# A change to a kernel

A Trainium2 kernel in Tile. Each change is traced through the code before it is run; then its result is given, and at the end why.

## The inputs

From the reference program:

~~~python
D_MODEL = 1024
BATCH = 1
SEQ = 2048
DEPTH = 1
N_META = 16
GRID_W = 64
Q_BLOCK = 128
ROPE_THETA = 10000.0
MLA_HEADS = 4
Q_LORA = 256
KV_LORA = 128
NOPE_DIM = 128
ROPE_DIM = 64
V_DIM = 128
QK_DIM = NOPE_DIM + ROPE_DIM
GQA_HEADS = 4
GQA_KV_HEADS = 2
GQA_DIM = 128
AXIAL_HALF = GQA_DIM // 2
MLA_WIDTH = MLA_HEADS * V_DIM
GQA_WIDTH = GQA_HEADS * GQA_DIM
MIX_WIDTH = MLA_WIDTH + GQA_WIDTH
IN_SPLITS = (Q_LORA, KV_LORA, ROPE_DIM, GQA_HEADS * GQA_DIM, GQA_KV_HEADS * GQA_DIM, GQA_KV_HEADS * GQA_DIM)
IN_COLS = sum(IN_SPLITS)
IN_OFFSETS = tuple(int(o) for o in np.cumsum(IN_SPLITS)[:-1])
N_EXPERTS = 32
TOP_K = 4
D_FF = D_MODEL
SWIGLU_LIMIT = 7.0
SWIGLU_ALPHA = 1.702
RMS_EPS = 1e-6
LN_EPS = 1e-5
DEEPNORM_ALPHA = (2.0 * DEPTH) ** 0.25
DEEPNORM_BETA = (8.0 * DEPTH) ** -0.25
kernel_name = 'hymba_mla_axialgqa_moe_deepnorm_encoder'
_drawn_inputs = setup_inputs
def setup_inputs(seed: int = 0) -> dict:
    key = jax.random.key(seed)
    ks = jax.random.split(key, 28)
    f32 = jnp.float32
    def nrm(k, shape, scale):
        return jax.random.normal(k, shape, f32) * scale
    def gain(k, shape):
        return 1.0 + 0.05 * jax.random.normal(k, shape, f32)
    Dp = DEPTH
    return {
        'x': jax.random.normal(ks[0], (BATCH, SEQ, D_MODEL), f32),
        'meta_tokens': nrm(ks[1], (N_META, D_MODEL), 1.0),
        'ln_emb_g': gain(ks[2], (D_MODEL,)),
        'ln_emb_b': nrm(ks[3], (D_MODEL,), 0.02),
        'w_in': nrm(ks[4], (Dp, D_MODEL, IN_COLS), D_MODEL ** -0.5),
        'g_q_a': gain(ks[5], (Dp, Q_LORA)),
        'w_q_b': nrm(ks[6], (Dp, Q_LORA, MLA_HEADS * QK_DIM), Q_LORA ** -0.5),
        'g_kv_a': gain(ks[7], (Dp, KV_LORA)),
        'w_kv_b': nrm(ks[8], (Dp, KV_LORA, MLA_HEADS * (NOPE_DIM + V_DIM)), KV_LORA ** -0.5),
        'g_q_gqa': gain(ks[9], (Dp, GQA_DIM)),
        'g_k_gqa': gain(ks[10], (Dp, GQA_DIM)),
        'g_o_mla': gain(ks[11], (Dp, MLA_WIDTH)),
        'g_o_gqa': gain(ks[12], (Dp, GQA_WIDTH)),
        'w_o': nrm(ks[13], (Dp, MIX_WIDTH, D_MODEL), DEEPNORM_BETA * MIX_WIDTH ** -0.5),
        'ln1_g': gain(ks[14], (Dp, D_MODEL)),
        'ln1_b': nrm(ks[15], (Dp, D_MODEL), 0.02),
        'w_router': nrm(ks[16], (Dp, D_MODEL, N_EXPERTS), D_MODEL ** -0.5),
        'b_router': nrm(ks[17], (Dp, N_EXPERTS), 0.01),
        'w_gate_up': nrm(ks[18], (Dp, N_EXPERTS, D_MODEL, 2 * D_FF), D_MODEL ** -0.5),
        'b_gate_up': nrm(ks[19], (Dp, N_EXPERTS, 2 * D_FF), 0.02),
        'w_down': nrm(ks[20], (Dp, N_EXPERTS, D_FF, D_MODEL), DEEPNORM_BETA * D_FF ** -0.5),
        'b_down': nrm(ks[21], (Dp, N_EXPERTS, D_MODEL), 0.02),
        'ln2_g': gain(ks[22], (Dp, D_MODEL)),
        'ln2_b': nrm(ks[23], (Dp, D_MODEL), 0.02),
    }
def setup_inputs(seed=0):
    import zlib
    import numpy as np
    out = dict(_drawn_inputs(seed))
    spreads = {}
    factors = {'b_router': 3.597, 'b_gate_up': 8.0, 'b_down': 6.418, 'ln2_b': 2.913}
    for name, (base, spread) in spreads.items():
        noise = np.random.default_rng([zlib.crc32(name.encode()), seed]).standard_normal(out[name].shape)
        drawn = base * np.exp(spread * noise) if base else spread * noise
        out[name] = __import__('jax').numpy.asarray(drawn.astype(out[name].dtype))
    for name, factor in factors.items():
        out[name] = (out[name] * factor).astype(out[name].dtype)
    return out
~~~

## The kernel

This version passes the check below. Parts that the changes do not touch are left out, as marked.

~~~python
import math
from contextlib import ExitStack
from functools import partial
from itertools import cycle
import numpy as np
import concourse.bass as bass
import concourse.tile as tile
from concourse import mybir
from concourse.bass import ds
from concourse.masks import make_identity
from concourse._compat import with_exitstack
F32 = mybir.dt.float32
# ... lines 13 to 17 left out
OP = mybir.AluOpType
# ... lines 19 to 21 left out
D = 1024
S = 2048
NM = 16
L = S + NM
NB = S // 128
# ... lines 27 to 30 left out
ALPHA = 2.0 ** 0.25
RMS_EPS = 1e-6
LN_EPS = 1e-5
LIMIT = 7.0
SW_ALPHA = 1.702
GATE_MAX = LIMIT / (1.0 + math.exp(-SW_ALPHA * LIMIT))
RAWS, AHEAD_HI, AHEAD_LO = 4, 3, 2
MLA_SCALE = 192.0 ** -0.5
GQA_SCALE = 128.0 ** -0.5
SAFE = 60.0
TS = S + 128
OB = 256
CAPS = [512, 476, 444, 424, 376, 348, 332, 316, 316, 312, 312, 304, 300, 300, 292, 284,
# ... lines 44 to 52 stand in the diff
        inv = np.power(10000.0, e).astype(np.float32)
        a = (pos.astype(np.float32)[:, None] * inv[None, :]).astype(np.float64)
        return np.cos(a).astype(np.float32), np.sin(a).astype(np.float32)
    pos = np.concatenate([np.arange(NM, L), np.arange(NM)])
    row = np.concatenate([np.repeat(np.arange(S // 64), 64), np.full(NM, -1)])
    col = np.concatenate([np.tile(np.arange(64), S // 64), np.arange(NM)])
    c1, s1 = cs(pos, 64)
    cr, sr = cs(row, 64)
    cc, sc = cs(col, 64)
# ... lines 62 to 69 left out
def setup(k, tc, ctx):
    nc = tc.nc
    k.tc, k.nc = tc, nc
    k.const = ctx.enter_context(tc.tile_pool(name="const", bufs=1))
# ... lines 74 to 88 left out
    k.ms_d = [d(f"ms{i}", [1, S]) for i in range(H)]
# ... lines 90 to 93 left out
    k.acc_d = d("acc_d", [S + 128, D])
    k.tbl_d = [d(f"tbl{i}", [NE * TS, 2]) for i in range(4)]
    k.ms = k.const.tile([128, NB // 4, 2, 4], F32, name="ms")
    k.flag = k.const.tile([1, 1], I32, name="flag")
    k.gshift = k.const.tile([128, 1], F32, name="gshift")
def split(k, hi, lo, src):
    k.nc.scalar.copy(hi, src)
    k.nc.vector.tensor_sub(lo, src, hi)
def rsqrt(k, *args):
    for _ in rsqrt_steps(k, *args):
        pass
def rsqrt_steps(k, pool, r, v, n, eps, name):
# ... lines 106 to 109 left out
    nc.vector.tensor_scalar(w, v, 1.0 / n, eps, op0=OP.mult, op1=OP.add)
    nc.scalar.activation(y, w, AF.Sqrt)
    yield
# ... lines 113 to 115 left out
    nc.vector.tensor_scalar(w, w, -0.5, 1.5, op0=OP.mult, op1=OP.add)
    nc.vector.tensor_mul(r, r, w)
def ln_stats(k, pool, src, P, name):
# ... lines 119 to 122 left out
    mv = pool.tile([128, 16], F32, name=name + "mv")
    nc.vector.bn_aggr(mv[:P, 0:2], st[:P].rearrange("p a b -> p (a b)"))
    rsqrt(k, pool, mv[:P, 2:3], mv[:P, 1:2], 1, LN_EPS, name + "rs")
    nc.vector.scalar_tensor_tensor(mv[:P, 3:4], mv[:P, 0:1], -1.0, mv[:P, 2:3], op0=OP.mult, op1=OP.mult)
    return mv
# ... lines 128 to 132 left out
def phase1(k, a):
    tc, nc = k.tc, k.nc
    with ExitStack() as ctx:
        wp = ctx.enter_context(tc.tile_pool(name="p1w", bufs=1))
        sb = ctx.enter_context(tc.tile_pool(name="p1s", bufs=2))
        ps = ctx.enter_context(tc.tile_pool(name="p1p", bufs=2, space=PSUM))
# ... lines 139 to 152 left out
        def raw(n):
            name, shape, dtype, bufs = next(spare)
# ... lines 155 to 163 left out
        def scaled(hi, lo, src, g):
            nc.scalar.activation(hi, src, AF.Copy, scale=g)
            nc.vector.scalar_tensor_tensor(lo, src, g, hi, op0=OP.mult, op1=OP.subtract)
        def load_b():
            qb = []
            for t in range(2):
                qb.append(sb.tile([128, 3, 256], F32R, name=("gh", "gl")[t]).rearrange("p a b -> p (a b)").bitcast(F32))
                nc.sync.dma_start(qb[t], a.w_q_b[0, t * 128:(t + 1) * 128, :])
            kv = []
            for t in range(2):
                kv.append(sb.tile([128, 2, 256], (F32, F32R)[t], name=("ev", "sqt")[t]).rearrange("p a b -> p (a b)").bitcast(F32))
# ... lines 175 to 184 left out
        rn = wp.tile([128, 2, H * (NB + 1)], F32, name="rn")
        nc.vector.memset(rn, 0.0)
        nn = wp.tile([1, 2, H * (NB // 2 + 1)], F32, name="nn")
# ... lines 188 to 190 left out
        def load(b):
            B_ = B()
            B_.b, B_.meta, B_.z = b, b == NB, {}
            B_.P, B_.t0 = (NM if B_.meta else 128), b * 128
            B_.x = sb.tile([128, D], F32, name="xt", bufs=3)
            nc.sync.dma_start(B_.x[:B_.P], a.meta_tokens if B_.meta else a.x[0, B_.t0:B_.t0 + 128, :])
            return B_
# ... lines 198 to 200 left out
        def norm(B_):
            P, x = B_.P, B_.x
            mv = ln_stats(k, sb, x, P, "l0")
            nc.scalar.activation(x[:P], x[:P], AF.Identity, bias=mv[:P, 3:4], scale=mv[:P, 2:3])
            nc.vector.tensor_mul(x[:P], x[:P], lng[:P])
            for n in range(2):
                ns = slice(n * 512, n * 512 + 512)
# ... lines 208 to 220 left out
        def z(B_, c):
            if c in B_.z:
                return B_.z.pop(c)
# ... lines 224 to 231 left out
        def rot(B_, dst, src, mla, nh):
# ... lines 233 to 239 left out
            mv, m2v = [t[:P, :nh * w].rearrange("p (h w) -> p h w", w=w) for t in (m, m2)]
# ... lines 241 to 243 left out
            nc.vector.tensor_mul(mv, src, cosb[:, None, :].to_broadcast([P, nh, w]))
# ... lines 245 to 248 left out
            for d_ in dst:
                nc.vector.tensor_add(d_, mv, m2v)
        def low(B_):
# ... lines 252 to 265 left out
            nc.scalar.copy(kp[:P], pz[:P, 384:448])
# ... lines 267 to 281 left out
        def gqa_q(B_):
# ... lines 283 to 291 left out
            for i in range(H):
                nc.vector.scalar_tensor_tensor(B_.tq[:P, i], pz[:P, i * 128:(i + 1) * 128], st[:P, 2 + i:3 + i],
                                               gqk[:P, 0], op0=OP.mult, op1=OP.mult)
            rot(B_, [B_.rt[:P, 0:4]], B_.tq[:P, 0:4], False, 4)
        def gqa_kv(B_):
# ... lines 297 to 301 left out
            nc.scalar.copy(vg[:P], pz[:P, 256:512])
            nc.sync.dma_start(k.vg_d[t0:t0 + P, :], vg[:P])
            rsqrt(k, sb, st[:P, 6:8], st[:P, 6:8], 128, RMS_EPS, "rs")
            for i in range(2):
                nc.vector.scalar_tensor_tensor(B_.tq[:P, 4 + i], pz[:P, i * 128:(i + 1) * 128], st[:P, 6 + i:7 + i],
                                               gqk[:P, 1], op0=OP.mult, op1=OP.mult)
            rot(B_, [B_.rt[:P, 4:6]], B_.tq[:P, 4:6], False, 2)
        def gqa_t(B_):
            P, t0 = B_.P, B_.t0
            rtt = sb.tile([128, 6, 128], F32, name="rtt", bufs=1)
            for lo_, hi_ in ((0, 4), (4, 6)):
# ... lines 313 to 317 left out
                nc.scalar.copy(rtt[:, lo_:hi_, :P], pt[:, :hi_ - lo_, :P])
            h0 = H if B_.meta else 0
            nc.sync.dma_start(k.g_d[:, h0:, t0:t0 + P], rtt[:, h0:, :P])
        def val(B_, G):
# ... lines 322 to 326 left out
            nc.scalar.copy(vm[:P], pv[:P])
# ... lines 328 to 335 left out
            nc.scalar.copy(qr[:P].rearrange("p h c -> p (h c)"), pr[:P, :256])
# ... lines 337 to 348 left out
        def pair(G, t0, meta):
# ... lines 350 to 358 left out
            for h in range(H):
# ... lines 360 to 366 left out
                if len(due) == 2:
                    norms(*due.pop(0))
                ev = sb.tile([128, 2, 256], F32, name="ev", bufs=2)
                if meta:
                    nc.scalar.copy(ev[:, 0, :n], pk[:, :n])
                else:
                    nc.scalar.copy(ev.rearrange("p a n -> p (a n)"), pk)
# ... lines 374 to 376 left out
                due.append((h, sqt))
# ... lines 378 to 380 left out
        blocks = {0: load(0)}
# ... lines 382 to 390 left out
        blocks[1] = load(1)
# ... lines 392 to 399 left out
        zf = sb.tile([128, 512], F32, name="vm", bufs=1)[:NB, :128]
# ... lines 401 to 418 left out
        for b in range(NB + 1):
# ... lines 420 to 425 left out
            if 0 < b < NB:
# ... lines 427 to 432 left out
            if b + 2 <= NB:
                blocks[b + 2] = load(b + 2)
# ... lines 435 to 440 left out
            if 0 < b < NB:
# ... lines 442 to 466 left out
        nc.vector.tensor_scalar(gm[:, 2:3], gm[:, 2:3], -(128.0 ** 0.5), SAFE, op0=OP.mult, op1=OP.add)
# ... lines 468 to 470 left out
def row_max(k, sb, ps, buf):
    tc, nc = k.tc, k.nc
    flag = nc.values_load(k.flag[0:1, 0:1], min_val=0, max_val=1)
    with tc.If(flag != 0):
        for h in range(H):
            part = {}
            for i, (nm, src, n) in enumerate((("k", k.kn_d[h], L), ("q", k.qn_d[h], S), ("kr", k.kr_d, L),
                                              ("qr", k.qr_d[h], S))):
                rows = 64 if "r" in nm else 128
# ... lines 480 to 505 left out
def attention(k, a, pre):
    tc, nc = k.tc, k.nc
    with ExitStack() as ctx:
        ld = ctx.enter_context(tc.tile_pool(name="ald", bufs=2))
        sb = ctx.enter_context(tc.tile_pool(name="asb", bufs=2))
        kv = ctx.enter_context(tc.tile_pool(name="akv", bufs=1))
        rp = ctx.enter_context(tc.tile_pool(name="arp", bufs=1))
        ps = ctx.enter_context(tc.tile_pool(name="aps", bufs=2, space=PSUM))
# ... lines 514 to 566 left out
        def load_q(u):
# ... lines 568 to 574 left out
            def rotated():
                raw = ld.tile([128, 512], F32, name="qraw")
                nc.sync.dma_start(raw, k.qr_d[u.h][:, sl])
                ms = sb.tile([65, 512], F32, name="ms")
# ... lines 579 to 641 left out
        def finish(u):
            z = ps.tile([128, 512], F32, name="z")
            rz = sb.tile([128, 512], F32, name="rz", bufs=1)
            if u.mla and u is not units[-1]:
                nc.tensor.matmul(z, ones_r, u.dh, start=True, stop=False)
                nc.tensor.matmul(z, ones_r, u.dl, start=False, stop=True)
                for c in range(4):
                    nc.vector.reciprocal(rz[:, c * 128:c * 128 + 128], z[:, c * 128:c * 128 + 128])
                    yield
            else:
                for c in range(4):
                    for i, d_ in enumerate((u.dh, u.dl)):
                        nc.tensor.matmul(z[:, 2 * c:2 * c + 2], d_[:, c * 128:(c + 1) * 128], ones_r[:, :2],
                                         start=i == 0, stop=i == 1)
                rt = sb.tile([128, 16], F32, name="rt")
                nc.vector.reciprocal(rt[:, :8], z[:, :8])
                yield
                zb = ps.tile([128, 512], F32, name="z")
                for c in range(4):
                    nc.tensor.transpose(zb[:, c * 128:(c + 1) * 128], rt[:, 2 * c:2 * c + 1].to_broadcast([128, 128]), k.ident)
                nc.scalar.copy(rz, zb)
                yield
            uo = sb.tile([128, 512], F32, name="uo", bufs=1)
            nc.vector.tensor_mul(uo, u.o, rz)
            row = (u.h if u.mla else H + u.h) * 128
            cs = slice(u.c * 512, u.c * 512 + 512)
            if u.h == 0:
                nc.scalar.activation(ssq[u.c], uo, AF.Square)
            else:
                nc.scalar.activation(rz, uo, AF.Square)
                (nc.vector if u.mla else nc.gpsimd).tensor_add(ssq[u.c], ssq[u.c], rz)
            nc.scalar.activation(uo, uo, AF.Copy, scale=go[:, row // 128:row // 128 + 1])
            nc.sync.dma_start(k.u_d[row:row + 128, cs], uo)
# ... lines 675 to 742 left out
        for _ in end:
# ... lines 744 to 783 left out
def project(k, a, pre):
# ... lines 785 to 794 left out
    k.r.bias = k.const.tile([128, 16, NE], F32, name="biasT")
# ... lines 796 to 799 left out
    with ExitStack() as ctx:
        wp = ctx.enter_context(tc.tile_pool(name="ow", bufs=1))
        sb = ctx.enter_context(tc.tile_pool(name="os", bufs=2))
        ps = ctx.enter_context(tc.tile_pool(name="op", bufs=2, space=PSUM))
# ... lines 804 to 848 left out
        before = wp.tile([128, 128], BF16, name="before")
        nc.vector.tensor_scalar(before, diff, 0.0, None, op0=OP.is_gt)
# ... lines 851 to 854 left out
        ln = {}
        for n, src in (("g", a.ln1_g), ("b", a.ln1_b)):
            ln[n] = pre.pool.tile([128, D], F32, name="wor", bufs=2)
# ... lines 858 to 866 left out
        bdr = sb.tile([128, D], F32, name="at")
# ... lines 868 to 871 left out
            zero = sb.tile([128, D], F32, name="at")
# ... lines 873 to 880 left out
        class P:
            def rows(self, t):
# ... lines 883 to 894 left out
        def add(x, g):
            t, n, grp = g // 4, g // 2 % 2, g % 2
            ns = slice(n * 512, n * 512 + 512)
            if g == 0:
                x.r = sb.tile([128, 2, D], F32, name="r", bufs=3)
                x.st = sb.tile([128, 2, 2, 6], F32, name="l1st")
                x.mv = sb.tile([128, 2, 4], F32, name="l1mv")
# ... lines 902 to 909 left out
        def norm(x):
            root = rsqrt_steps(k, sb, x.mv[:, :x.nt, 2], x.mv[:, :x.nt, 1], 1, LN_EPS / ALPHA ** 2, "l1rs")
# ... lines 912 to 916 left out
            for t in range(x.nt):
                for ns in (slice(0, 512), slice(512, D)) if x.nt == 1 else (slice(0, D),):
                    nc.scalar.activation(x.r[:, t, ns], x.r[:, t, ns], AF.Identity, bias=x.mv[:, t, 3:4],
                                         scale=x.mv[:, t, 2:3])
# ... lines 921 to 988 left out
        def gates(x):
# ... lines 990 to 992 left out
            nc.vector.tensor_reduce(gt, ohg.rearrange("p t k e -> p t e k"), axis=AX.X, op=OP.add)
            x.g3 = sb.tile([128, 2, 3, NE], F32R, name="g3")[:, :x.nt]
            nc.scalar.copy(x.g3[:, :, 0:2], gt[:, :, None, :].to_broadcast([128, x.nt, 2, NE]))
# ... lines 996 to 1003 left out
        def enter(x):
# ... lines 1005 to 1007 left out
            nc.vector.tensor_reduce(lin, ps4, axis=AX.X, op=OP.add)
            li = lists[:, x.t0:x.t0 + x.nt]
            nc.vector.scalar_tensor_tensor(li, x.ixf, float(TS), lin, op0=OP.mult, op1=OP.add)
            if x.t0 + x.nt < NB:
# ... lines 1012 to 1018 left out
        def turn_g(x):
# ... lines 1020 to 1023 left out
            nc.scalar.copy(x.g3t[:, :x.nt], pg[:96, 0:x.nt])
        def base(x, t, queue=nc.sync):
            at = sb.tile([128, D], F32, name="at")
            for n in range(2):
                ns = slice(n * 512, n * 512 + 512)
                pb = ps.tile([128, 512], F32, name="pb")
                nc.tensor.matmul(pb, x.g3t[:, t], bd[:, ns], start=True, stop=True)
                nc.vector.scalar_tensor_tensor(at[:, ns], x.r[:, t, ns], ALPHA, pb, op0=OP.mult, op1=OP.add)
            queue.dma_start(k.acc_d[x.rows(t), :], at)
        def order(x):
# ... lines 1034 to 1045 left out
            nc.vector.scalar_tensor_tensor(e, cr, k.r.n, lower, op0=OP.is_equal, op1=OP.mult)
            nc.vector.tensor_add(g, g, e)
            nc.vector.tensor_reduce(rank, g, axis=AX.X, op=OP.add)
# ... lines 1049 to 1052 left out
            nc.vector.tensor_scalar(k.r.off, pe[:1, 0:NE], float(TS), None, op0=OP.mult)
        groups = [(i, 2) for i in range(0, NB - 2, 2)] + [(NB - 2, 1), (NB - 1, 1)]
        xs = []
        u, raw = u0, pre.load_u(1)
        z = None
        for p, (t0, nt) in enumerate(groups):
# ... lines 1059 to 1061 left out
            y = xs[-1] if xs else None
            xs.append(x)
            if p == len(groups) - 1:
                break
            more = t0 + 2 < NB and (t0 + nt) % 2 == 0
            last = norm(y) if y else iter(())
            mix(x, 0)
            if p == 0:
                mix(x, 2)
                mix(x, 4)
                squares(k, ps.tile([128, 512], F32, name="pb"), pre.ssq, NB // 4 - 1, True)
            else:
                add(y, 4 * y.nt - 1)
            next(last, None)
# ... lines 1076 to 1080 left out
            next(last, None)
            if more:
                nu[2](1)
                u, h = nu, pre.load_h(sb, t0 // 2 + 1, "ht")
                if t0 + 4 < NB:
                    raw = pre.load_u(t0 // 2 + 2)
            next(last, None)
            if z:
                base(z, 0)
            if p == 0:
                add(x, 0)
                add(x, 2)
                mix(x, 3)
            mix(x, 1)
            if p:
                add(x, 0)
            add(x, 1)
            next(last, None)
# ... lines 1099 to 1111 left out
            if p:
                add(x, 2)
            if nt > 1:
                add(x, 3)
# ... lines 1116 to 1118 left out
            if nt > 1:
                mix(x, 5)
                add(x, 4)
# ... lines 1122 to 1126 left out
            if nt > 1:
                mix(x, 6)
                add(x, 5)
# ... lines 1130 to 1134 left out
            if nt > 1:
                mix(x, 7)
                add(x, 6)
# ... lines 1138 to 1140 left out
        add(y, 3)
        next(rest)
        mix(x, 1)
        for _ in rest:
            pass
        add(x, 0)
        add(x, 1)
        base(z, 0)
        base(z, 1)
        with tc.manual_schedule():
# ... lines 1151 to 1154 left out
            add(x, 2)
# ... lines 1156 to 1158 left out
            add(x, 3)
            next(rest)
            next(rest)
            choose(y)
            place(y)
            for _ in rest:
# ... lines 1165 to 1180 left out
            order(x)
# ... lines 1182 to 1184 left out
def experts(k, a, out):
    tc, nc = k.tc, k.nc
    with ExitStack() as ctx:
        wp = ctx.enter_context(tc.tile_pool(name="ew", bufs=1))
        sb = ctx.enter_context(tc.tile_pool(name="es", bufs=2))
        ps = ctx.enter_context(tc.tile_pool(name="ep", bufs=2, space=PSUM))
# ... lines 1191 to 1194 left out
        def biases():
# ... lines 1196 to 1201 left out
            yield
            nc.scalar.copy(k.r.bias.rearrange("p m r -> p (m r)"), pbias)
        def leftover():
# ... lines 1205 to 1207 left out
            nc.vector.tensor_reduce(cc[:, 2:3], e, axis=AX.X, op=OP.add)
            nc.vector.tensor_sub(cc[:, 3:4], k.r.n, cc[:, 2:3])
            jr = wp.tile([NE, S // OB], F32, name="jr")
            nc.vector.tensor_scalar(jr, irow[:, :S // OB], float(OB), cc[:, 3:4], op0=OP.mult, op1=OP.is_lt)
            nc.vector.tensor_reduce(cc[:, 4:5], jr, axis=AX.X, op=OP.add)
            yield
# ... lines 1214 to 1219 left out
            nc.vector.scalar_tensor_tensor(cc[:, 7:8], ecol, float(TS), cc[:, 2:3], op0=OP.mult, op1=OP.add)
            nc.vector.scalar_tensor_tensor(cc[:, 0:1], cc[:, 5:6], -float(OB), cc[:, 7:8], op0=OP.mult, op1=OP.add)
# ... lines 1222 to 1226 left out
            yield
# ... lines 1228 to 1231 left out
            nc.vector.scalar_tensor_tensor(k.r.io, irow[:1], float(OB), po[:1, 256:256 + MAXI], op0=OP.mult, op1=OP.add)
        def biases_more():
            bv = k.r.bias.rearrange("c (m t) r -> c m t r", t=2)
            nc.vector.tensor_scalar_mul(biasa, bv[:, :, 0], SW_ALPHA)
            nc.vector.tensor_scalar_add(bv[:, :, 1], bv[:, :, 1], 1.0)
        def rows_of_biases():
            raws = []
            for c in range(2):
                raws.append(sb.tile([128, D], F32, name=f"y{c}", bufs=1))
# ... lines 1241 to 1244 left out
            yield
            for c in range(2):
                cs = slice(c * D, c * D + D)
                nc.scalar.copy(bst[:64, cs], raws[c][:64])
                nc.vector.tensor_sub(bst[32:64, cs], raws[c][32:64], bst[32:64, cs])
        def load(j, c):
            raw = big(k.big, c)[:, :2048].rearrange("p (t n) -> p t n", t=8)
            w, o = (a.w_gate_up, c * 256) if c < 8 else (a.w_down, (c - 8) * 256)
            src = w[0, ds(j.e, 1), :, o:o + 256]
            nc.sync.dma_start(raw, src.rearrange("o (t p) n -> p (o t) n", p=128))
            return raw
        def parts(j, c, raw):
            hi = sb.tile([128, 8, 256], F32R, name="whi", bufs=AHEAD_HI + 1)
            h = hi
            if c < 8 and j.mode != "ts":
                h = hi.rearrange("p t (two c) -> p t two c", two=2)
                raw = raw.rearrange("p t (c two) -> p t two c", two=2)
            nc.scalar.copy(h, raw)
            yield
            lo = sb.tile([128, 8, 256], F32R, name="wlo", bufs=AHEAD_LO + 1)
            l = lo
            if c < 8 and j.mode != "ts":
                l = lo.rearrange("p t (two c) -> p t two c", two=2)
            nc.vector.tensor_sub(l, raw, h)
            yield hi, lo
# ... lines 1270 to 1275 left out
        def index(j):
# ... lines 1277 to 1284 left out
            if j.last:
# ... lines 1286 to 1291 left out
                nc.vector.tensor_scalar(free[:, :nb], j.gate[:, :nb, 0], 0.0, f[:, 1:2], op0=OP.is_equal, op1=OP.mult)
                nc.vector.tensor_add(j.gate[:, :nb, 1], j.gate[:, :nb, 1], free[:, :nb])
            nc.vector.tensor_scalar(free[:, :nb], j.gate[:, :nb, 0], 0.0, row, op0=OP.is_equal, op1=OP.mult)
            nc.vector.scalar_tensor_tensor(j.idx[:, :nb], j.gate[:, :nb, 0], -1.0, free[:, :nb], op0=OP.add, op1=OP.add)
            if j.mode == "ts":
                j.sel = sb.tile([64, 128], F32R, name="sel")
                nc.scalar.copy(j.sel, r2[:, j.r:j.r + 1].to_broadcast([64, 128]))
        def rows(j, i, xg=None):
            n = j.tb[i][1]
            if xg is None:
                xg = sb.tile([128, D], F32, name="xg")
            nc.gpsimd.indirect_dma_start(out=xg[:n], out_offset=None, in_=k.h1_d,
                                         in_offset=bass.IndirectOffsetOnAxis(ap=j.idx[:n, i:i + 1], axis=0))
            return xg
        def turns(j, names=("tr",)):
            n_, names = j.n, cycle(names)
            def one(i, g):
                if i == 0 and g == 0:
                    j.x = sb.tile([128, 8, 1024], F32R, name="x", bufs=1)
                if g == 0:
                    j.xg = j.early.pop(0) if j.early else rows(j, i)
                t0, n = j.tb[i]
                pt = ps.tile([128, 4, 128], F32, name=next(names))
                for q in range(4):
                    c = g * 4 + q
                    nc.tensor.transpose(pt[:, q, :n], j.xg[:n, c * 128:(c + 1) * 128], k.ident[:n, :n])
                gs = slice(g * 4, g * 4 + 4)
                split(k, j.x[:, gs, t0:t0 + n], j.x[:, gs, n_ + t0:n_ + t0 + n], pt[:, :, :n])
            return [lambda i=i, g=g: one(i, g) for i in range(len(j.tb)) for g in range(2)]
        def gated(s, g, l, src):
            nc.vector.tensor_scalar(l, l, 1.0 + LIMIT, 1.0 - LIMIT, op0=OP.min, op1=OP.max)
            if isinstance(src, tuple):
                nc.vector.scalar_tensor_tensor(g, src[0], src[1], s, op0=OP.add, op1=OP.mult)
            else:
                nc.vector.tensor_mul(g, src, s)
            nc.vector.scalar_tensor_tensor(g, g, GATE_MAX, l, op0=OP.min, op1=OP.mult)
        def temps(n, w):
            return [sb.tile([128, 512], F32, name=x)[:n, :w] for x in ("ga", "li", "si")]
        def up_ts(j, c, w):
# ... lines 1331 to 1338 left out
            def after():
                g, l, s = temps(n, 128)
                nc.scalar.activation(s, pz[:, 0::2], AF.Sigmoid, scale=SW_ALPHA)
                nc.scalar.activation(l, pz[:, 1::2], AF.Identity, bias=k.ones[:n, 0:1])
                gated(s, g, l, pz[:, 0::2])
                yield
                pt = ps.tile([128, 4, 128], F32, name="tr")
                nc.tensor.transpose(pt[:, 0, :n], g, k.ident[:n, :n])
                yield
                nc.scalar.copy(j.ah[:, c, :n], pt[:, 0, :n])
                yield
                nc.vector.tensor_sub(j.al[:, c, :n], pt[:, 0, :n], j.ah[:, c, :n])
                yield
            return after()
        def up_ws(j, f, w):
            n = j.n
            o = []
            for t in range(2):
                pz = ps.tile([128, 512], F32, name="gl"[t])
                cs = slice(t * 128, t * 128 + 128)
                for i in range(8):
                    wh = w[0][:, i, cs]
                    if j.mode == "w3":
# ... lines 1362 to 1367 left out
                o.append(pz)
            bg, bl, ba = j.bias[:, 2 * f:2 * f + 1], j.bias[:, 2 * f + 1:2 * f + 2], j.biasa[:, f:f + 1]
            def after():
                g, l, s = temps(128, n)
                if j.mode == "w3":
                    nc.scalar.activation(s, o[0][:, :n], AF.Sigmoid, scale=SW_ALPHA, bias=ba)
                    nc.scalar.activation(l, o[1][:, :n], AF.Identity, bias=bl)
                    yield
                    gated(s, g, l, (o[0][:, :n], bg))
                else:
                    nc.scalar.activation(g, o[0][:, n:2 * n], AF.Identity, bias=bg)
                    nc.scalar.activation(l, o[1][:, n:2 * n], AF.Identity, bias=bl)
                    nc.vector.tensor_add(g, g, o[0][:, :n])
                    nc.scalar.activation(s, g, AF.Sigmoid, scale=SW_ALPHA)
                    yield
                    nc.vector.tensor_add(l, l, o[1][:, :n])
                    gated(s, g, l, g)
                yield
                nc.scalar.copy(j.ah[:, f, :n], g)
                yield
                nc.vector.tensor_sub(j.al[:, f, :n], g, j.ah[:, f, :n])
                yield
            return after()
        PASSES = [(p, 0, f) for f in range(7) for p in range(2)] + [(0, 1, f) for f in range(7)]
        PASSES += [(0, 0, 7), (1, 0, 7), (0, 1, 7)]
        def rows_out(j, i):
            n = j.tb[i][1]
            nc.gpsimd.indirect_dma_start(
                out=k.acc_d, out_offset=bass.IndirectOffsetOnAxis(ap=j.idx[:n, i:i + 1], axis=0),
                in_=j.y[i][:n], in_offset=None, compute_op=OP.add)
        def ln_consts():
            t = wp.tile([128, 2 * D], F32R, name="bst").bitcast(F32)
# ... lines 1400 to 1406 stand in the diff
                self.st = sb.tile([128, len(xs), parts, 6], F32, name=f"{name}st{self.n}", bufs=parts)
                self.mv = sb.tile([128, len(xs), 4], F32, name=f"{name}mv{self.n}", bufs=4)
            def stats(self, t, i, n):
                w = D // n
                nc.vector.bn_stats(self.st[:, t, i], self.xs[t][:, i * w:i * w + w])
            def root(self, n):
                for t in range(self.n):
                    nc.vector.bn_aggr(self.mv[:, t, 0:2], self.st[:, t, :n].rearrange("p a b -> p (a b)"))
                mv, e = self.mv[:, :self.n], nc.gpsimd
                mean, w, r, t = (mv[:, :, i] for i in range(4))
                e.tensor_scalar(w, w, LN_EPS, -0.5, op0=OP.add, op1=OP.mult)
                e.tensor_scalar(r.bitcast(I32), w.bitcast(I32), -0.5, ROOT_BITS, op0=OP.mult, op1=OP.add)
                for i in range(3):
                    e.tensor_mul(t, r, r)
# ... lines 1421 to 1475 stand in the diff
            for i, (t0, n) in enumerate(j.tb):
                if i % 2 == 0:
                    t = big(k.big, i // 2)
                x = Rows([t[:, i % 2 * D:i % 2 * D + D]], "lz", 4)
                nc.gpsimd.indirect_dma_start(out=x.xs[0], out_offset=None, in_=k.acc_d,
                                             in_offset=bass.IndirectOffsetOnAxis(ap=j.idx[:, i:i + 1], axis=0))
                j.z.append(x)
        def rows_end(j, i, c, py):
            x = j.z[i]
            cs = slice(c * 256, c * 256 + 256)
            z, mv = x.xs[0], x.mv[:, 0]
            nc.vector.scalar_tensor_tensor(z[:, cs], py, j.gate[:, i, 1:2], z[:, cs], op0=OP.mult, op1=OP.add)
            x.stats(0, c, 4)
            if c < 3:
                return
            y = sb.tile([128, D], F32, name=f"y{i}", bufs=1)
            at = bass.IndirectOffsetOnAxis(ap=j.idx[:, i:i + 1], axis=0)
            nc.gpsimd.indirect_dma_start(out=k.acc_d, out_offset=at, in_=z, in_offset=None)
# ... lines 1494 to 1511 stand in the diff
            py = ps.tile([128, 512], F32, name="dn")[:n, :256]
            def seg(o0, o1):
                for o in range(o0, o1):
                    p, q, f = PASSES[o]
                    nc.tensor.matmul(py, (j.ah, j.al)[p][:, f, t0:t0 + n], w[q][:, f], start=o == 0, stop=o == 23)
            def after():
                if j.last:
                    yield from rows_end(j, i, c, py)
                else:
                    nc.scalar.activation(j.y[i][:n, c * 256:c * 256 + 256], py, AF.Copy, scale=j.gate[:n, i, 1:2])
                    if c == 3:
# ... lines 1523 to 1539 stand in the diff
                    nc.tensor.transpose(pt[:nt, i], yt[:, t0:t0 + nt], k.ident)
                yield
                cs = slice(c * 256 + m * 128, c * 256 + m * 128 + 128)
                for i, (t0, nt) in enumerate(j.tb):
                    nc.scalar.activation(j.y[i][:nt, cs], pt[:nt, i], AF.Copy, scale=j.gate[:nt, i, 1:2])
                    if c == 3 and m == 1:
# ... lines 1546 to 1552 stand in the diff
                r = order[len(jobs)]
                j = K()
                j.r, j.n = r, CAPS[r]
                j.mode = "ts" if j.n <= 128 else "w2" if j.n <= 248 else "w3"
                j.dw, j.last = thin(j.n), len(jobs) == NE - 1
                j.e = nc.sync.value_load(k.r.eid[0:1, r:r + 1], min_val=0, max_val=NE - 1)
                j.off = nc.sync.value_load(k.r.off[0:1, r:r + 1], min_val=0, max_val=(NE - 1) * TS)
                j.bias, j.biasa, j.early = k.r.bias[:, :, r], biasa[:, :, r], []
                start(j)
                jobs.append(j)
# ... lines 1563 to 1565 left out
        def fetch(n):
            while len(raws) < min(n, len(stream)):
                p, c = stream[len(raws)]
                raws.append(load(job(p), c))
        def high():
            i = len(opened)
            if i < len(stream) and i - len(got) <= AHEAD_HI - AHEAD_LO:
                fetch(i + 1)
                p, c = stream[i]
                opened.append(parts(job(p), c, raws[i]))
                next(opened[i])
        def low():
            i = len(got)
            if i < len(stream):
                if i == len(opened):
                    high()
                got.append(next(opened[i]))
                fetch(i + 1 + RAWS)
        def finish(gen):
            for _ in gen or ():
                pass
        class Line:
            after = late = None
            def step(self, seg, cuts, after, unit, fill, flush, mid=()):
                if seg:
                    seg(0, cuts[0])
                finish(self.late)
                prev, self.after, self.late = self.after, after, None
                if flush:
                    finish(prev)
                next(prev or iter(()), None)
                if unit:
                    low()
                next(prev or iter(()), None)
                for g in mid:
                    next(g, None)
                if unit:
                    high()
                next(prev or iter(()), None)
                self.late = prev
                for i in range(1, len(cuts)):
                    if i == 2:
                        for f in fill:
                            f()
                    seg(cuts[i - 1], cuts[i])
                if len(cuts) < 3:
# ... lines 1612 to 1619 stand in the diff
                after = (up_ts if j.mode == "ts" else up_ws)(j, f, w)
                line.step(None, [], after, units and not (held and f == 7), [], False, extra.get(f - 0.5, ()))
                for g in extra.get(f, ()):
                    next(g, None)
                if f == 5 and after_j:
                    index(after_j)
            nb = len(j.tb)
            nxt = turns(after_j) if after_j else []
            if j.last:
# ... lines 1629 to 1631 left out
            per = 2 if j.dw else nb
            cuts = [(0, 1), (1, 2), (2, 4)] if j.last else [(c, c + 1) for c in range(4)]
            steps = [(c, i) for c0, c1 in cuts for i in range(per) for c in range(c0, c1)]
            for done, (c, i) in enumerate(steps):
                seg, after = (down_ws if j.dw else down_ts)(j, c, i, get(8 + c))
                take = 2 if j.mode == "w2" and not done else -(-len(nxt) // (4 * per - done))
                line.step(seg, [24] if done else [12, 21, 24], after, units and (i == 0 or held and done == 1), nxt[:take], not done)
                nxt = nxt[take:]
                for g in extra.get(8 + done, ()):
                    next(g, None)
        with tc.manual_schedule():
# ... lines 1643 to 1645 left out
            for i in range(len(j.tb)):
                if i % 2 == 0:
                    t = big(k.big, 1 + i // 2)
                j.early.append(rows(j, i, t[:, i % 2 * D:i % 2 * D + D]))
            bias = biases()
            next(bias)
            rest = leftover()
            next(rest)
            first = turns(j, ("tr", "dn", "l"))
            high()
            finish(bias)
# ... lines 1657 to 1666 left out
            for p in range(NE):
# ... lines 1668 to 1670 left out
                elif p == NE - 1:
                    ln_consts()
                    ln = norms()
                    extra = {f: [ln] * TICKS.count(f) for f in TICKS}
                j = job(p)
                run(line, j, lambda c: got[p * 12 + c], job(p + 1) if p + 1 < NE else None, True, extra)
            finish(line.late)
            finish(line.after)
        ni = nc.values_load(k.r.ni[0:1, 0:1], min_val=0, max_val=MAXI)
        with tc.For_i(0, ni) as it:
            j = K()
            j.n, j.mode, j.dw, j.last, j.early = OB, "w3", False, False, []
            j.e = nc.sync.value_load(k.r.ie[0:1, ds(it, 1)], min_val=0, max_val=NE - 1)
            j.off = nc.sync.value_load(k.r.io[0:1, ds(it, 1)], min_val=0, max_val=NE * TS - OB)
            j.bias = sb.tile([128, 16], F32, name="obias")
            ov = j.bias.rearrange("c (m t) -> c m t", t=2)
# ... lines 1687 to 1695 left out
            def piece(c):
                steps = parts(j, c, load(j, c))
                next(steps)
                return next(steps)
            run(line, j, piece, None, False)
            finish(line.late)
            finish(line.after)
            row = k.big.tile([128, 4], I32, name="idx", bufs=3)
            nc.vector.tensor_scalar(row[:, :len(j.tb)], j.gate[:, :len(j.tb), 0], -1.0, 0.0, op0=OP.add, op1=OP.max)
            for i in range(len(j.tb)):
                at = bass.IndirectOffsetOnAxis(ap=row[:, i:i + 1], axis=0)
                x = Rows([sb.tile([128, D], F32, name="xg")])
                nc.gpsimd.indirect_dma_start(out=x.xs[0], out_offset=None, in_=k.acc_d, in_offset=at)
# ... lines 1709 to 1716 stand in the diff
    k = K()
    setup(k, tc, ctx)
    phase1(k, a)
    with tc.tile_pool(name="big", bufs=1) as k.big:
        with tc.tile_pool(name="pre", bufs=1) as pool:
            pre = Ahead(k, a, pool)
            attention(k, a, pre)
            project(k, a, pre)
# ... lines 1725 to 1745 left out
~~~

## The check

Each version is built for the chip and then run in the instruction-level simulator with its race detector on. The run must end, and the outputs must be finite and agree with the reference within bounds. A version can fail by a data race, a semaphore race, a deadlock, NaN or inf, wrong values, a read of memory that it has not written, or a refusal by the build. The simulator fills memory that was never written with NaN and refuses most reads of bytes that still belong to an earlier tile. Tile gives a tile its slot at its first write; tiles of one tag take their slots in the order in which the code first writes them, while other ready work may be reordered; a deadlock over slots is found when the kernel is built.

## Change 1, to the kernel above

~~~diff
--- before.py
+++ after.py
@@ -44,9 +44,9 @@
         264, 244, 244, 232, 216, 212, 208, 200, 200, 188, 160, 128, 128, 128, 128, 128]
 MAXI = 8192 // OB + NE
 ROOT_BITS = float(0x5f3759df - 2 ** 30 - 2 ** 22)
-TICKS = [0] + [f + h for f in range(2, 7) for h in (-0.5, -0.5, 0)] + [6.5, 7, 8] + [8 + f for f in (1, 2, 2, 3, 5, 5, 6, 7, 8, 9, 10, 11, 12)]
+TICKS = [0] + [f / 2 for f in range(5, 15)] + [8 + f for f in (0, 2, 3, 5, 6, 8, 10, 12)]
 def thin(n):
-    return 256 < n <= 332 or 384 < n < 440
+    return 128 < n <= 216 or 256 < n <= 332 or 384 < n < 460
 def tables():
     def cs(pos, dim):
         e = (-np.arange(0, dim, 2, dtype=np.float32) / np.float32(dim)).astype(np.float64)
@@ -1400,7 +1400,6 @@
             nc.sync.dma_start(t[:, :D], bcast(a.ln2_g, D))
             nc.sync.dma_start(t[:, D:], bcast(a.ln2_b, D))
             k.r.ln = t[:, :D], t[:, D:]
-        HALVES = slice(0, 512), slice(512, D)
         class Rows:
             def __init__(self, xs, name="l2", parts=2):
                 self.xs, self.n = xs, len(xs)
@@ -1421,55 +1420,37 @@
                     e.tensor_mul(t, t, w)
                     e.tensor_scalar_add(t, t, 1.5)
                     e.tensor_mul(r, r, t)
-                e.tensor_mul(t, mean, r)
-                e.tensor_scalar_mul(t, t, -1.0)
             def root_now(self, n):
                 nc.vector.bn_aggr(self.mv[:, 0, 0:2], self.st[:, 0, :n].rearrange("p a b -> p (a b)"))
                 mv = self.mv[:, 0]
                 rsqrt(k, sb, mv[:, 2:3], mv[:, 1:2], 1, LN_EPS, "l2rs")
-                nc.vector.scalar_tensor_tensor(mv[:, 3:4], mv[:, 0:1], -1.0, mv[:, 2:3], op0=OP.mult, op1=OP.mult)
-            def scale(self, to):
-                mv = self.mv[:, :self.n]
-                for t in range(self.n):
-                    for h in HALVES:
-                        nc.scalar.activation(to[t][:, h], self.xs[t][:, h], AF.Identity, bias=mv[:, t, 3:4],
-                                             scale=mv[:, t, 2:3])
-            def shift(self, to, *engines):
+            def apply(self, to):
                 g, b = k.r.ln
                 for t in range(self.n):
-                    for h, e in zip(HALVES, engines):
-                        nc.vector.tensor_mul(to[t][:, h], to[t][:, h], g[:, h])
-                        e.tensor_add(to[t][:, h], to[t][:, h], b[:, h])
+                    nc.vector.scalar_tensor_tensor(to[t], self.xs[t], self.mv[:, t, 0:1], g, op0=OP.subtract, op1=OP.mult)
+                    nc.vector.scalar_tensor_tensor(to[t], to[t], self.mv[:, t, 2:3], b, op0=OP.mult, op1=OP.add)
         def norms():
             held, names = {}, cycle(("xg", "xg", "y3", "y2", "y1", "y0"))
-            def load(p):
-                if p < NB // 2:
-                    xs = []
-                    for t in (2 * p, 2 * p + 1):
-                        name = next(names)
-                        xs.append(sb.tile([128, D], F32, name=name, bufs=2 if name == "xg" else 1))
-                        nc.sync.dma_start(xs[-1], k.acc_d[t * 128:t * 128 + 128, :])
-                    held[p] = Rows(xs)
-            load(0)
+            def load(t):
+                if t < NB:
+                    name = next(names)
+                    x = sb.tile([128, D], F32, name=name, bufs=2 if name == "xg" else 1)
+                    nc.sync.dma_start(x, k.acc_d[t * 128:t * 128 + 128, :])
+                    held[t] = x
+            for t in range(3):
+                load(t)
             yield
-            for p in range(NB // 2 + 2):
-                if p - 1 in held:
-                    held[p - 1].scale(held[p - 1].xs)
-                if p in held:
-                    for t in range(2):
-                        for i in range(2):
-                            held[p].stats(t, i, 2)
-                    held[p].root(2)
-                yield
-                if p - 1 in held:
-                    held[p - 1].shift(held[p - 1].xs, nc.gpsimd, nc.gpsimd)
-                if p > 1:
-                    x = held.pop(p - 2)
-                    for t in range(2):
-                        rows = slice((2 * p - 4 + t) * 128, (2 * p - 3 + t) * 128)
-                        nc.sync.dma_start(out[0, rows, :], x.xs[t])
-                yield
-                load(p + 1)
+            for t in range(NB + 2):
+                if t - 2 in held:
+                    x = held.pop(t - 2)
+                    x.apply(x.xs)
+                    nc.sync.dma_start(out[0, (t - 2) * 128:(t - 1) * 128, :], x.xs[0])
+                if t in held:
+                    held[t] = Rows([held[t]])
+                    for i in range(2):
+                        held[t].stats(0, i, 2)
+                    held[t].root(2)
+                load(t + 3)
                 yield
         def sums(j):
             j.z = []
@@ -1494,18 +1475,12 @@
             nc.vector.bn_aggr(mv[:, 0:2], x.st[:, 0].rearrange("p a b -> p (a b)"))
             root = rsqrt_steps(k, sb, mv[:, 2:3], mv[:, 1:2], 1, LN_EPS, "l2rs")
             next(root)
+            g, b_ = k.r.ln
+            nc.vector.scalar_tensor_tensor(y, z, mv[:, 0:1], g, op0=OP.subtract, op1=OP.mult)
             if i + 1 < len(j.tb):
-                finish(root)
-                nc.vector.scalar_tensor_tensor(mv[:, 3:4], mv[:, 0:1], -1.0, mv[:, 2:3], op0=OP.mult, op1=OP.mult)
-                x.scale([y])
-                for _ in range(3):
-                    yield
-                x.shift([y], nc.gpsimd, nc.gpsimd)
-            else:
-                g, b_ = k.r.ln
-                nc.vector.scalar_tensor_tensor(y, z, mv[:, 0:1], g, op0=OP.subtract, op1=OP.mult)
-                finish(root)
-                nc.vector.scalar_tensor_tensor(y, y, mv[:, 2:3], b_, op0=OP.mult, op1=OP.add)
+                yield
+            finish(root)
+            nc.vector.scalar_tensor_tensor(y, y, mv[:, 2:3], b_, op0=OP.mult, op1=OP.add)
             nc.gpsimd.indirect_dma_start(out=out[0], out_offset=at, in_=y, in_offset=None)
         def down_ts(j, c, i, w):
             t0, n = j.tb[i]
@@ -1523,17 +1498,29 @@
                         rows_out(j, i)
                 yield
             return seg, after()
+        MERGED = [(0, f) for f in range(6)] + [(1, 0), (1, 1), (0, 6)] + [(1, f) for f in range(2, 7)] + [(0, 7), (1, 7)]
         def down_ws(j, c, m, w):
             n = j.n
-            py = ps.tile([128, 512], F32, name="dn")[:, :n]
+            py = ps.tile([128, 512], F32, name="dn")
+            ms = slice(m * 128, m * 128 + 128)
             def seg(o0, o1):
+                if j.mode == "w2":
+                    for o in range(o0 * 2 // 3, o1 * 2 // 3):
+                        q, f = MERGED[o]
+                        v = slice(0, n if q else 2 * n)
+                        nc.tensor.matmul(py[:, v], w[q][:, f, ms], j.a[:, f, v], start=o == 0, stop=o == 15)
+                    return
                 for o in range(o0, o1):
                     p, q, f = PASSES[o]
-                    nc.tensor.matmul(py, w[q][:, f, m * 128:m * 128 + 128], (j.ah, j.al)[p][:, f, :n],
+                    nc.tensor.matmul(py[:, :n], w[q][:, f, ms], (j.ah, j.al)[p][:, f, :n],
                                      start=o == 0, stop=o == 23)
             def after():
                 yt = sb.tile([128, 512], F32, name="ga")
-                nc.scalar.copy(yt[:, :n], py)
+                if j.mode == "w2":
+                    nc.scalar.copy(yt[:, :n], py[:, n:2 * n])
+                    nc.vector.tensor_add(yt[:, :n], yt[:, :n], py[:, :n])
+                else:
+                    nc.scalar.copy(yt[:, :n], py[:, :n])
                 yield
                 pt = ps.tile([128, 4, 128], F32, name="tr")
                 for i, (t0, nt) in enumerate(j.tb):
@@ -1546,7 +1533,7 @@
                         rows_out(j, i)
                 yield
             return seg, after()
-        order = [i for p in zip(range(1, 16), [26, 25, 24, 23, 22, 21, 20, 19, 18, 31, 30, 29, 28, 27, 17]) for i in p] + [16, 0]
+        order = [i for p in zip(range(1, 16), [16, 25, 24, 23, 22, 21, 20, 19, 18, 31, 30, 29, 28, 27, 17]) for i in p] + [26, 0]
         jobs = []
         def job(p):
             while len(jobs) <= p:
@@ -1612,8 +1599,9 @@
                     for f in fill:
                         f()
         def run(line, j, get, after_j, units, extra={}):
-            j.ah = sb.tile([128, 8, 512], F32R, name="ah", bufs=1)
-            j.al = sb.tile([128, 8, 512], F32R, name="al", bufs=1)
+            j.a = sb.tile([128, 8, 1024], F32R, name="a", bufs=1)
+            o = j.n if j.dw and j.mode == "w2" else 512
+            j.ah, j.al = j.a[:, :, :512], j.a[:, :, o:o + 512]
             held = j.mode == "w2"
             for f in range(8):
                 w = get(f)
@@ -1709,8 +1697,7 @@
                 for h in range(2):
                     x.stats(0, h, 2)
                 x.root_now(2)
-                x.scale(x.xs)
-                x.shift(x.xs, nc.vector, nc.gpsimd)
+                x.apply(x.xs)
                 nc.gpsimd.indirect_dma_start(out=out[0], out_offset=at, in_=x.xs[0], in_offset=None)
 @with_exitstack
 def kernel_body(ctx: ExitStack, tc: tile.TileContext, a, out):
~~~

### Trace

1. The hunks in order.
- `TICKS` becomes 1 + 10 + 8 = 19 entries; `thin` widens to n in 129..216 and up to 459.
- `Rows` loses `scale`, `shift` and `mv[...,3]`, and gains `apply`; `HALVES` goes.
- `norms` works on single 128-row blocks with tags `xg`, `y3`..`y0`, and with `l2st1`/`l2mv1`.
- `rows_end` uses one form with one yield for all but the last block.
- `down_ws` gains a merged "w2" path over `j.a`, bank `dn`.
- `order` swaps ranks 16 and 26.
- `run` merges tags `ah` and `al` into `a`.
- The leftover loop calls `apply`.

2. Which ranks change mode? By `CAPS`, ranks 20..26 are 216, 212, 208, 200, 200, 188, 160: all "w2" (n <= 248) and now `dw`. Rank 2 (444) joins `dw` in "w3"; rank 16 (264) was already `dw`. `order` has 1..15 zipped with 16, 25..18, 31..27, 17, then 26, 0: every rank occurs once, 32 in all, and rank 0 (512, "w3", not `dw`) stays last.

3. Layout of `a`. [128, 8, 1024] F32R is 32 KiB per partition, the same as two tiles of 16 KiB. For "w2" with `dw`, `o = j.n`, so `j.al = j.a[:, :, n:n+512]`; with n = 216 it ends at 728 < 1024. `up_ws` writes `j.ah[:, f, :n]` and `j.al[:, f, :n]`, which are columns 0..n and n..2n. The merged read `j.a[:, f, 0:2n]` covers just those, so no unwritten column is read. In every other mode `o = 512`, and the halves are disjoint.

4. Merged arithmetic. `MERGED` has 6+2+1+5+2 = 16 entries: (0,f) and (1,f) for f = 0..7 once each. q = 0 gives hi·ah in columns 0..n and hi·al in n..2n; q = 1 adds lo·ah to columns 0..n. That is the product set of `PASSES`. Does the start flag cover the later narrower writes? Entry 0 is (0,0), which writes all 2n columns and clears the bank. The Trainium skill's PSUM page says a matmul without first_mm adds where the bit is set, which is so for all 2n columns from then on. 2n is at most 432, inside one 512-column bank.

5. Are f = 6 and f = 7 read too early in the first down step? Cuts 12, 21, 24 become 8, 14, 16. Entries 0..7 are (0,0..5), (1,0), (1,1). At that moment the f = 5 generator has been finished by `finish(self.late)` in step f = 7; the f = 6 one may still owe its `al` write. f <= 5 only, so it is right. Then `finish(self.late)` completes f = 6, and `flush` (`not done`) completes f = 7. Entries 8..13 touch f <= 6, and 14..15 touch f = 7. Cut [24] alone gives 0..16. Closed by the emission order in `step`.

6. Evacuation. `nc.scalar.copy(yt[:, :n], py[:, n:2 * n])`, then `tensor_add(yt, yt, py[:, :n])`. The vector instruction has one PSUM and one SBUF tensor, which is legal. Both read the same bank, but the add needs `yt`, so it comes after the copy: no bank conflict. The transposes use two blocks, e.g. 128 + 32 for n = 160; with n = 444 four blocks fill `pt[128,4,128]`, exactly a bank.

7. Weight counts for "w2" with `dw`: `per = 2`, and nb was also 2, so the 8 steps and units (7 up, four i == 0, one at done == 1) still total 12. The consecutive held jobs 17 and 26 each settle their debt at done == 1. `take` for rank 0's 8 turns at p = 30: 2, then 1 at each of six steps; all are emitted.

8. `norms` tick count: one yield after three loads, then 18 trips: 19 yields for 19 ticks. Trip t is tick index t+1. Ticks 2.5..6.5 are met by `extra.get(f - 0.5)` at f = 3..7, and the others by integer keys. All trips run, so every block is stored.

9. Slots in `norms`. At trip t, `load(t + 3)` takes the tag of block t-3, whose store was emitted at trip t-1. Six tags/slots (xg twice) match blocks t-2..t+3. `l2mv1` has 4 buffers and `l2st1` has 2; at most blocks t-1 and t remain when `Rows(t)` has been made after `apply` of t-2. No later access is waited for.

10. Do `rows_end`'s `y0`..`y3` meet live `norms` tiles? Last-job steps: done 9, 11, 13, 15 are (c = 3, i = 0..3), and their generators run one step later. Last users of the tags: y0 block 11, y1 block 10, y2 block 15, y3 block 14. Block 11 is applied at trip 13, index 14, tick 13, done 5; block 15 at trip 17, tick 20, done 12; block 14 at trip 16, tick 18, done 10. `y0` is first written in step 10, `y2` in step 14, `y3` after done 15. All later than the stores, so no slot deadlock.

11. Suspicion: is `out` overwritten with stale rows? `rows_end` for i = 0 now scatters to `out` on its second `next`, inside step 10; for i = 1 inside step 12. `norms` stores block 14 after step 10 and block 15 after step 12. So block 14's store follows scatter 0, and block 15's follows scatters 0 and 1. Tile orders them as traced, so there is no race, but a row in both would keep the old sum, since block 15 was loaded at trip 12 (done 3).
 Such a row needs list position below 128 with token >= 1792, or below 256 with token >= 1920. Positions come from `before` (`diff > 0`) and `li = ixf * TS + lin`, apparently counting in token order; part of that code is left out. Rank 0 is the busiest expert, with at least 8192/32 = 256 entries on average grounds, and a cap of 512. With about 500 entries over 2048 tokens, position 127 lies near token 512 and position 255 near 1024. The stored late blocks are thus met only by i = 2 or 3, whose scatters come in steps 14 and at the end, after done 12. Closed for these inputs, with a margin resting on the data.

12. Are the loads of `acc_d` late enough? Job 30's last generator is advanced three times in step f = 0, which reaches `rows_out` for `c == 3 and m == 1`; tick 0 comes after that step. The adds are thus emitted first. `rows_end`'s own `acc_d` scatter begins in step 10, after the last load at done 3.

13. Normalisation. `apply`: (x - mean)·g, then times `mv[2]`, plus b, equal to the former form. `root` still writes `r` = index 2 on GpSimd from the variance; `mv[3]` is written by `e.tensor_mul(t, r, r)` before use as scratch. `k.r.ln` is set by `ln_consts()` before `norms()`. Operands are full 128-partition SBUF tensors starting in one quadrant. In `rows_end`, `root` is finished on the following `next` with no other `l2rs` in between; the final block has no yield. `y` is written from `z` first.

14. Weighing. No count, bank or slot fails. The riskiest new access is the block 14/15 store to `out` emitted after the first scatters of the last expert; the token-ordered list (`li`) keeps their rows apart. Hidden users of `HALVES` or `scale` cannot be seen. The forecast is a pass.

Verdict before the run: it passes the check (chance of passing: 87 in 100).

### Result

The version passed the check.

## Why change 1 passed

A near version produced NaN or inf:

~~~text
output 0 (1, 2048, 1024): relative error nan (under 2e-2 is asked for); farthest at (0, 1920, 0): nan for -0.20589549839496613; 96256 of 2097152 elements are not finite
~~~

From that version to this one:

~~~diff
--- before.py
+++ after.py
@@ -45,7 +45,7 @@
 MAXI = 8192 // OB + NE
 ROOT_BITS = float(0x5f3759df - 2 ** 30 - 2 ** 22)
-TICKS = [0] + [f / 2 for f in range(5, 16)] + [8 + f for f in (1, 3, 5, 6, 8, 10, 12)]
+TICKS = [0] + [f / 2 for f in range(5, 15)] + [8 + f for f in (0, 2, 3, 5, 6, 8, 10, 12)]
 def thin(n):
-    return 256 < n <= 332 or 384 < n < 440
+    return 128 < n <= 216 or 256 < n <= 332 or 384 < n < 460
 def tables():
     def cs(pos, dim):
@@ -1499,15 +1499,27 @@
                 yield
             return seg, after()
+        MERGED = [(0, f) for f in range(6)] + [(1, 0), (1, 1), (0, 6)] + [(1, f) for f in range(2, 7)] + [(0, 7), (1, 7)]
         def down_ws(j, c, m, w):
             n = j.n
-            py = ps.tile([128, 512], F32, name="dn")[:, :n]
+            py = ps.tile([128, 512], F32, name="dn")
+            ms = slice(m * 128, m * 128 + 128)
             def seg(o0, o1):
+                if j.mode == "w2":
+                    for o in range(o0 * 2 // 3, o1 * 2 // 3):
+                        q, f = MERGED[o]
+                        v = slice(0, n if q else 2 * n)
+                        nc.tensor.matmul(py[:, v], w[q][:, f, ms], j.a[:, f, v], start=o == 0, stop=o == 15)
+                    return
                 for o in range(o0, o1):
                     p, q, f = PASSES[o]
-                    nc.tensor.matmul(py, w[q][:, f, m * 128:m * 128 + 128], (j.ah, j.al)[p][:, f, :n],
+                    nc.tensor.matmul(py[:, :n], w[q][:, f, ms], (j.ah, j.al)[p][:, f, :n],
                                      start=o == 0, stop=o == 23)
             def after():
                 yt = sb.tile([128, 512], F32, name="ga")
-                nc.scalar.copy(yt[:, :n], py)
+                if j.mode == "w2":
+                    nc.scalar.copy(yt[:, :n], py[:, n:2 * n])
+                    nc.vector.tensor_add(yt[:, :n], yt[:, :n], py[:, :n])
+                else:
+                    nc.scalar.copy(yt[:, :n], py[:, :n])
                 yield
                 pt = ps.tile([128, 4, 128], F32, name="tr")
@@ -1588,6 +1600,7 @@
                         f()
         def run(line, j, get, after_j, units, extra={}):
-            j.ah = sb.tile([128, 8, 512], F32R, name="ah", bufs=1)
-            j.al = sb.tile([128, 8, 512], F32R, name="al", bufs=1)
+            j.a = sb.tile([128, 8, 1024], F32R, name="a", bufs=1)
+            o = j.n if j.dw and j.mode == "w2" else 512
+            j.ah, j.al = j.a[:, :, :512], j.a[:, :, o:o + 512]
             held = j.mode == "w2"
             for f in range(8):
~~~

The schedule of `norms` is where the near version broke. The generator has one yield after the first loads and one in each of 18 trips, so it needs 19 advances, and block 15 is stored only in the last trip. `run` looks keys up as `extra.get(f - 0.5, ())` and `extra.get(f, ())` for f = 0..7, then `extra.get(8 + done, ())`. Half keys therefore end at 6.5. Here `range(5, 15)` gives 2.5 to 7.0, all reachable, and 1 + 10 + 8 makes 19 advances.

The near version also listed 19 entries, but `range(5, 16)` includes 7.5, which no lookup asks for. Only 18 advances ran and trip 17 never did, so rows 1920 to 2047 were not stored by `norms`. The message matches: farthest at row 1920, and 96256 / 1024 = 94 rows not finite. The other 34 of that block's 128 rows fit the scatters to `out` from `rows_end` or the leftover loop. The rule comes from the code; the simulator's NaN fill made the omission visible. The merged down pass is sound in its own right: `MERGED` holds 16 entries, and the first writes all 2n columns.

On a chip. No chip run of this version is shown, and a pass in the simulator leaves that open.

The trace in hindsight. The forecast was right. Step 8 decided it: it counted yields against ticks and also tested which keys `extra.get` can reach, exactly where the near version lost 7.5. Step 14 nevertheless named a different access, the late stores to `out`, as the riskiest. Step 11 rested on the left-out ranking code and on token density; the pass settles it for these inputs only, and a list with late tokens among its first positions is not run. Steps 6, 7, 10 and 12 relied on the left-out shape of `j.tb`, and step 10 did not examine the left-out allocation of `j.y`. The pass also settles the doubt about hidden users of `HALVES` and `scale`.

To carry over. When a table of keys paces a generator that nothing drains afterwards, check each key against the lookups that the loop really makes, as well as the number of entries against the yields.
